# A change to a kernel

A Trainium2 kernel in Tile. Each change is traced through the code before it is run; then its result is given, and at the end why.

## The inputs

From the reference program:

~~~python
D_MODEL = 1024
BATCH = 1
SEQ = 128
DEPTH = 2
DEC_BATCH = 1
DEC_SEQ = 256
PAST_LEN = 128
GRID_W = 64
N_MIXERS = 2
N_ATTN_LAYERS = (DEPTH + 1) // 2
N_SSM_LAYERS = DEPTH // 2
N_MOD = 9
D_FF = 2816
MLA_HEADS = 16
Q_LORA = 512
KV_LORA = 256
QK_NOPE = 64
QK_ROPE = 32
V_HEAD = 64
QK_HEAD = QK_NOPE + QK_ROPE
MLA_IN = Q_LORA + KV_LORA + QK_ROPE
CACHE_DIM = KV_LORA + QK_ROPE
ROPE_BASE = 10000.0
Q_BLOCK = 128
SSM_EXPAND = 2
D_INNER = SSM_EXPAND * D_MODEL
SSM_HEADDIM = 64
SSM_HEADS = D_INNER // SSM_HEADDIM
SSM_GROUPS = 4
D_STATE = 128
CONV_W = 5
CONV_DIM = D_INNER + 2 * SSM_GROUPS * D_STATE
SSM_IN = D_INNER + CONV_DIM + 2 * SSM_HEADS
CHUNK = 128
EPS = 1e-6
kernel_name = 'hybrid_mla_ssd_prefix_diffusion_step'
~~~

The reference program's inputs, by name, type and shape:

~~~text
x_prompt: float32 [1, 128, 1024]
x_sample: float32 [1, 256, 1024]
cache_mla: float32 [1, 1, 128, 288]
state_ssm: float32 [1, 1, 2, 32, 64, 128]
c: float32 [1, 1024]
c_ctx: float32 [1024]
mod_w: float32 [2, 1024, 9216]
mod_b: float32 [2, 9216]
norm_g: float32 [2, 3, 1024]
ffn_w_in: float32 [2, 2, 1024, 5632]
ffn_w_out: float32 [2, 2, 2816, 1024]
mla_w_in: float32 [1, 1024, 800]
mla_q_norm: float32 [1, 512]
mla_kv_norm: float32 [1, 256]
mla_wq_b: float32 [1, 512, 1536]
mla_wkv_b: float32 [1, 256, 2048]
mla_wo: float32 [1, 1024, 1024]
ssm_w_in: float32 [1, 1024, 5184]
ssm_conv_w: float32 [1, 5, 3072]
ssm_conv_b: float32 [1, 3072]
ssm_dt_bias: float32 [1, 2, 32]
ssm_a_log: float32 [1, 2, 32]
ssm_d: float32 [1, 2, 32]
ssm_norm_g: float32 [1, 2048]
ssm_w_out: float32 [1, 2048, 1024]
final_norm_g: float32 [1024]
~~~

## The kernel

This version passes the check below.

~~~python
import math
from contextlib import ExitStack
import concourse.bass as bass
import concourse.tile as tile
from concourse import mybir
from concourse._compat import with_exitstack
F32 = mybir.dt.float32
F32R = mybir.dt.float32r
AF = mybir.ActivationFunctionType
ALU = mybir.AluOpType
AX = mybir.AxisListType
P = 128
D = 1024
KT = 8
NCTX = 128
NLAT = 256
NTOK = 384
NX = 386
DFF = 2816
NFF = 22
HEADS = 16
SHEADS = 32
NTAU = 16
EPS = 1e-6
ATT_SCALE = 1.0 / math.sqrt(96.0)
SEGS = ((0, 0, NCTX), (1, NCTX, NTOK))
UNIT = 8
HEAD = 3
FFN_UNITS = 66
N_UNITS = 4 * FFN_UNITS + 27 + 57
MOD_SECS = 18
_CST = {}
_off = 0
for _name, _n in (("modb", 144), ("norm_g", 48), ("final_g", 8), ("q_norm", 4), ("kv_norm", 2),
                  ("conv_w", 120), ("conv_b", 24), ("dt_bias", 1), ("a_log", 1), ("d0", 16), ("d1", 16),
                  ("ssm_g", 16), ("cc", 16)):
    _CST[_name] = (_off, _off + _n)
    _off += _n
N_CST = _off
_TAB = {}
_off = 0
for _name, _n in (("ident", 128), ("ones", 128), ("triu", 128), ("tril", 128), ("sup", 128), ("slo", 128)):
    _TAB[_name] = (_off, _off + _n)
    _off += _n
N_TAB = _off
@with_exitstack
def kernel_body(ctx, tc, xT_d, wstream, mod01, modw, crow_d, cst_d, tab_d, rope_d, ckvT_d, krT_d, h0_d,
                            y_d, cache_d, state_d, keys):
    nc = tc.nc
    mm = nc.tensor.matmul
    tt = nc.vector.tensor_tensor
    stt = nc.vector.scalar_tensor_tensor
    ts = nc.vector.tensor_scalar
    act = nc.scalar.activation
    pers = ctx.enter_context(tc.tile_pool(name="pers", bufs=1, reuse_waits="tile"))
    psum = ctx.enter_context(tc.tile_pool(name="psum", bufs=7, space=bass.MemoryType.PSUM))
    psmod = ctx.enter_context(tc.tile_pool(name="psmod", bufs=1, space=bass.MemoryType.PSUM))
    def bank(name):
        return psum.tile([P, 512], F32, tag="ps", name=name)
    cst = pers.tile([P, N_CST], F32, tag="cst", name="cst")
    tab = pers.tile([P, N_TAB], F32, tag="tab", name="tab")
    xT = pers.tile([P, KT, NTOK], F32, tag="xT", name="xT")
    xh = pers.tile([P, KT, NX], F32R, tag="xh", name="xh")
    xl = pers.tile([P, KT, NX], F32R, tag="xl", name="xl")
    mod = pers.tile([P, 144, 2], F32, tag="mod", name="mod")
    gs = pers.tile([P, KT, 2], F32, tag="gs", name="gs")
    hg = pers.tile([P, KT, 2], F32, tag="hg", name="hg")
    cst32 = pers.tile([P, KT, 32], F32, tag="cst32", name="cst32")
    acc = pers.tile([P, NTOK], F32, tag="acc", name="acc")
    rext = pers.tile([P, NX], F32, tag="rext", name="rext")
    dg = pers.tile([P, NTOK], F32, tag="dg", name="dg")
    def C(name, i=0, n=1):
        a = _CST[name][0] + i
        return cst[:, a:a + n]
    def T(name):
        a, b = _TAB[name]
        return tab[:, a:b]
    nc.sync.dma_start(cst, cst_d)
    nc.vector.memset(cst32, 0.0)
    nc.vector.memset(rext, 1.0)
    raws, his, los = {}, {}, {}
    pos = [0]
    def stream_dma(u):
        if u >= N_UNITS:
            return
        raws[u] = pers.tile([P, 1024], F32, tag="raw", name=f"raw{u}", bufs=4)
        nc.sync.dma_start(raws[u], wstream[u])
    def stream_split(u):
        if u >= N_UNITS:
            return
        his[u] = pers.tile([P, 1024], F32R, tag="whi", name=f"whi{u}", bufs=3)
        los[u] = pers.tile([P, 1024], F32R, tag="wlo", name=f"wlo{u}", bufs=3)
        nc.scalar.copy(his[u], raws[u])
        tt(out=los[u], in0=raws[u], in1=his[u], op=ALU.subtract)
        raws.pop(u)
        stream_dma(u + 4)
    def stream_used(u):
        his.pop(u)
        los.pop(u)
        stream_split(u + 3)
    def wmm(out, key, rh, rl, start, stop):
        u, c = divmod(pos[0], UNIT)
        pos[0] += 1
        keys.append(key)
        wh, wl = his[u][:, c * P:(c + 1) * P], los[u][:, c * P:(c + 1) * P]
        mm(out, wl, rh, start=start, stop=False)
        mm(out, wh, rl, start=False, stop=False)
        mm(out, wh, rh, start=False, stop=stop)
        if c == UNIT - 1:
            stream_used(u)
    def mod_round(r, pool):
        raw = pool.tile([P, KT, 512], F32, tag="mod01", name=f"mod01_{r}", bufs=4)
        for i in range(4):
            nc.sync.dma_start(raw[:, 2 * i:2 * i + 2, :], mod01[r][:, 2 * i:2 * i + 2, :])
        def run():
            ks = slice(2 * r, 2 * r + 2)
            ps = psmod.tile([P, 512], F32, tag="psmod", name=f"psmod_{r}")
            for kt in range(KT):
                g = kt % 4
                mm(ps[32 * g:32 * g + 32, :], cst32[:, kt, :], raw[:, kt, :], start=(kt < 4), stop=(kt >= 4),
                   tile_position=(0, 32 * g))
            sb = pool.tile([P, 512], F32, tag="modsb", name=f"modsb_{r}", bufs=2)
            nc.scalar.copy(sb, ps)
            yield
            pt = bank("modT")
            for q in range(4):
                nc.tensor.transpose(pt[:, q * P:(q + 1) * P], sb[:, q * P:(q + 1) * P], T("ident"))
            red = pool.tile([P, 4, 2], F32, tag="modred", name=f"modred_{r}", bufs=2)
            nc.vector.tensor_reduce(out=red, in_=pt.rearrange("p (b g z) -> p b z g", b=4, g=4)[:, :, 0:2, :],
                                    axis=AX.X, op=ALU.add)
            dst = mod[:, 0:2 * KT, :].rearrange("p (c k) s -> p c k s", c=2)
            mb = C("modb", 0, 2 * KT).rearrange("p (c k) -> p c k", c=2)
            for i in range(2):
                tt(out=dst[:, :, ks, i], in0=red[:, :, i].rearrange("p (c k) -> p c k", c=2), in1=mb[:, :, ks], op=ALU.add)
            prep_scale(0, 0, ks)
            prep_shift(0, 0, ks)
            for kt in (2 * r, 2 * r + 1):
                prep_x(kt)
            yield
        return run()
    silu_d = tc.dram_tile([2, 1024], F32, name="silu_d")
    def mod_steps(a, b, pool, junk):
        raw, steps = {}, []
        if a == b:
            return steps
        crow = pool.tile([P, 2, 1024], F32, tag="crow", name="crow")
        def load(n):
            if a + n < b:
                raw[n] = pool.tile([P, 1024], F32, tag="modraw", name=f"modraw{n}", bufs=2)
                nc.sync.dma_start(raw[n], modw[(a + n) // KT - 2, (a + n) % KT])
        def begin():
            for n in range(2):
                load(n)
            nc.gpsimd.dma_start(crow, silu_d.partition_broadcast(P))
        def step(n, s):
            j = a + n
            nc.vector.tensor_tensor_reduce(out=junk(), in0=raw[n], in1=crow[:, s, :], scale=1.0, scalar=C("modb", j),
                                           op0=ALU.mult, op1=ALU.add, accum_out=mod[:, j, s:s + 1])
            if s:
                raw.pop(n)
                load(n + 2)
        for n in range(b - a):
            for s in range(2):
                steps.append((1, lambda n=n, s=s: step(n, s)))
        steps.insert(0, (0, begin))
        return steps
    class Fill:
        def __init__(self, steps, slots, skip=0):
            self.steps, self.slots, self.at, self.done = list(steps), slots - skip, -skip, 0
            self.total = sum(w for w, _ in steps)
        def __call__(self, rest=False):
            self.at += 1
            upto = self.total * self.at / self.slots
            while self.steps and (rest or self.done + self.steps[0][0] <= upto + 1e-6):
                w, go = self.steps.pop(0)
                go()
                self.done += w
    def sec(layer, s):
        a = (layer * 9 + s) * KT
        return mod[:, a:a + KT, :]
    def rstd(sq, inv_n, out):
        ps = bank("rs")
        for c in range(3):
            mm(ps[:, c:c + 1], sq[:, c * P:(c + 1) * P], T("ones")[:, 0:1], start=True, stop=True)
        v, r, w = (pers.tile([P, 3], F32, tag=f"rs{i}", name=f"rs{i}", bufs=2) for i in range(3))
        ts(out=v, in0=ps[:, 0:3], scalar1=inv_n, scalar2=EPS, op0=ALU.mult, op1=ALU.add)
        act(r, v, AF.Sqrt)
        nc.vector.reciprocal(r, r)
        stt(out=w, in0=r, scalar=-0.5, op0=ALU.mult, in1=r, op1=ALU.mult)
        tt(out=w, in0=w, in1=v, op=ALU.mult)
        stt(out=r, in0=w, scalar=1.5, op0=ALU.add, in1=r, op1=ALU.mult)
        for c in range(3):
            ts(out=dg[:, c * P:(c + 1) * P], in0=T("ident"), scalar1=r[:, c:c + 1], scalar2=None, op0=ALU.mult)
        def spread():
            pb = bank("rb")
            mm(pb[:, :NTOK], T("ones"), dg, start=True, stop=True)
            nc.scalar.copy(out, pb[:, :NTOK])
        return spread
    def prep_scale(layer, sub, ks=slice(0, KT)):
        sc = sec(layer, 3 * sub + 1)
        g = C("norm_g", (layer * 3 + sub) * KT, KT)
        for s in range(2):
            stt(out=gs[:, ks, s], in0=sc[:, ks, s], scalar=1.0, op0=ALU.add, in1=g[:, ks], op1=ALU.mult)
    def prep_shift(layer, sub, ks=slice(0, KT)):
        sh = sec(layer, 3 * sub)[:, ks]
        nc.scalar.copy(xh[:, ks, NTOK:NX], sh)
        tt(out=xl[:, ks, NTOK:NX], in0=sh, in1=xh[:, ks, NTOK:NX], op=ALU.subtract)
    def prep_x(kt):
        for s, a, b in SEGS:
            act(xh[:, kt, a:b], xT[:, kt, a:b], AF.Copy, scale=gs[:, kt, s:s + 1])
        for s, a, b in SEGS:
            stt(out=xl[:, kt, a:b], in0=xT[:, kt, a:b], scalar=gs[:, kt, s:s + 1], op0=ALU.mult,
                in1=xh[:, kt, a:b], op1=ALU.subtract)
    def square(kt, first, room=None):
        if first:
            act(acc, xT[:, kt, :], AF.Square)
        else:
            sq = pers.tile([P, NTOK], F32, tag="sq", name=f"sq{kt}", bufs=2) if room is None else room
            act(sq, xT[:, kt, :], AF.Square)
            tt(out=acc, in0=acc, in1=sq, op=ALU.add)
    def norm_stat():
        return rstd(acc, 1.0 / D, rext[:, 0:NTOK])
    def in_first_pair(keyf, m0, m1):
        p0, p1 = bank("in0"), bank("in1")
        spread = None
        for m, ps in ((m0, p0), (m1, p1)):
            for k in range(KT - 1):
                wmm(ps[:, :NX], keyf(m, k), xh[:, k, :], xl[:, k, :], k == 0, False)
            if m == m0:
                spread = norm_stat()
        for m, ps in ((m0, p0), (m1, p1)):
            k = KT - 1
            wmm(ps[:, :NX], keyf(m, k), xh[:, k, :], xl[:, k, :], False, True)
        return p0, p1, spread
    def in_tile(keyf, m):
        ps = bank("in")
        for k in range(KT):
            wmm(ps[:, :NX], keyf(m, k), xh[:, k, :], xl[:, k, :], k == 0, k == KT - 1)
        return ps
    def residual(m, ps, gate, nxt, room=None):
        for s, a, b in SEGS:
            stt(out=xT[:, m, a:b], in0=ps[:, a:b], scalar=gate[:, m, s:s + 1], op0=ALU.mult,
                in1=xT[:, m, a:b], op1=ALU.add)
        if nxt != "final":
            prep_x(m)
        square(m, m == 0, room)
    def next_prep(nxt):
        if nxt != "final":
            prep_scale(*nxt)
            prep_shift(*nxt)
    def ffn_key(layer, which):
        return lambda m, k: ("fi", layer, which, m, k)
    def head_mm(keyf, tiles, k0):
        for m, ps in tiles:
            for k in (k0, k0 + 1):
                wmm(ps[:, :NX], keyf(m, k), xh[:, k, :], xl[:, k, :], k == 0, k == KT - 1)
    def ffn(layer, which, mods, nxt, head=None):
        sub = 0 if which == 0 else 2
        with tc.tile_pool(name=f"ffn{layer}{which}", bufs=1, reuse_waits="tile") as fp:
            ah = fp.tile([P, NFF, NTOK], F32R, tag="ah", name="ah")
            al = fp.tile([P, NFF, NTOK], F32R, tag="al", name="al")
            work = [None]
            steps = mod_steps(mods[0], mods[2], fp, lambda: work[0][:, 0:1024])
            cut = 2 * (mods[1] - mods[0]) + 1
            slots, skip = (2 * (NFF - HEAD) - 1, 0) if head is not None else (2 * NFF - 3, 4)
            fill_in, fill_out = Fill(steps[:cut], slots, skip), Fill(steps[cut:], 4 * KT - 3)
            keyf = ffn_key(layer, which)
            def evac(j, pg, pu):
                w = work[0] = fp.tile([P, 1024 + 2 * NX + NTOK], F32, tag="work", name=f"work{j}", bufs=2)
                g, u, sg = w[:, 1024:1024 + NX], w[:, 1024 + NX:1024 + 2 * NX], w[:, 1024 + 2 * NX:]
                tt(out=g, in0=pg[:, :NX], in1=rext, op=ALU.mult)
                tt(out=u, in0=pu[:, :NX], in1=rext, op=ALU.mult)
                for s, a, b in SEGS:
                    act(sg[:, a:b], g[:, a:b], AF.Silu, bias=g[:, NTOK + s:NTOK + s + 1])
                for s, a, b in SEGS:
                    stt(out=sg[:, a:b], in0=u[:, a:b], scalar=u[:, NTOK + s:NTOK + s + 1], op0=ALU.add,
                        in1=sg[:, a:b], op1=ALU.mult)
                nc.scalar.copy(ah[:, j, :], sg)
                nc.gpsimd.tensor_tensor(out=al[:, j, :], in0=sg, in1=ah[:, j, :], op=ALU.subtract)
            if head is not None:
                head_mm(keyf, head[0:2], KT - 2)
                spread = norm_stat()
                head_mm(keyf, head[2:], KT - 2)
                spread()
                for j in range(HEAD):
                    evac(j, head[2 * j][1], head[2 * j + 1][1])
                first = HEAD
            else:
                pg0, pu0, spread = in_first_pair(keyf, 0, NFF)
                first = 1
            for j in range(first, NFF):
                pg = in_tile(keyf, j)
                fill_in()
                if head is None and j == 1:
                    spread()
                pu = in_tile(keyf, NFF + j)
                if head is None and j == 1:
                    evac(0, pg0, pu0)
                evac(j, pg, pu)
                fill_in()
            fill_in(True)
            gate = sec(layer, 3 * sub + 2)
            ts(out=hg, in0=gate, scalar1=0.5, scalar2=None, op0=ALU.mult)
            next_prep(nxt)
            for m in range(KT):
                ps = bank("fo")
                work[0] = fp.tile([P, 1024 + 2 * NX + NTOK], F32, tag="work", name=f"workout{m}", bufs=2)
                for k in range(NFF):
                    wmm(ps[:, :NTOK], ("fo", layer, which, m, k), ah[:, k, :], al[:, k, :], k == 0, k == NFF - 1)
                    if k in (4, 9, 14, 19):
                        fill_out()
                residual(m, ps, hg, nxt, work[0][:, 1024:1024 + NTOK])
            fill_out(True)
    def mla(mods, nxt):
        layer = 0
        with ExitStack() as st:
            mp = st.enter_context(tc.tile_pool(name="mla", bufs=1, reuse_waits="tile"))
            def keyf(m, k):
                return ("mi", m, k)
            def mt(shape, tag, bufs, dt=F32):
                return mp.tile(shape, dt, tag=tag, name=tag, bufs=bufs)
            def et(shape, tag, bufs):
                return ep.tile(shape, F32, tag=tag, name=tag, bufs=bufs)
            def lt(shape, tag):
                return lp.tile(shape, F32, tag=tag, name=tag, bufs=2)
            ckvh, ckvl = mt([P, 2, 512], "ckvh", 1, F32R), mt([P, 2, 512], "ckvl", 1, F32R)
            qph, qpl = mt([P, 4, NTOK], "qph", 1, F32R), mt([P, 4, NTOK], "qpl", 1, F32R)
            oh, ol = mt([P, KT, NTOK], "oh", 1, F32R), mt([P, KT, NTOK], "ol", 1, F32R)
            kext = [mt([P, 512], f"kext{i}", 1) for i in range(4)]
            vt = mt([P, 4, 1024], "vt", 1)
            rq = mt([P, NTOK], "rqt", 1)
            early = st.enter_context(ExitStack())
            ep = early.enter_context(tc.tile_pool(name="mlaearly", bufs=1, reuse_waits="tile"))
            cck = et([P, 2, NCTX], "cck", 1)
            nc.gpsimd.dma_start(cck, ckvT_d)
            krot = et([P, NTOK], "krot", 1)
            nc.gpsimd.dma_start(rq, rope_d[:, 0])
            nc.gpsimd.dma_start(krot, rope_d[:, 1])
            for i in range(4):
                nc.gpsimd.dma_start(kext[i][64:128, 384:512], krT_d)
            def evac(ps):
                t = et([P, NX], "t", 2)
                tt(out=t, in0=ps[:, :NX], in1=rext, op=ALU.mult)
                return t
            def biased(out, t):
                for s, a, b in SEGS:
                    act(out[:, a:b], t[:, a:b], AF.Identity, bias=t[:, NTOK + s:NTOK + s + 1])
            *pk, spread = in_first_pair(keyf, 4, 5)
            pr = in_tile(keyf, 6)
            spread()
            pq0 = in_tile(keyf, 0)
            nc.scalar.copy(ckvh[:, :, 384:512], cck)
            tt(out=ckvl[:, :, 384:512], in0=cck, in1=ckvh[:, :, 384:512], op=ALU.subtract)
            kva = et([P, 2, NTOK], "kva", 1)
            kacc = et([P, NTOK], "kacc", 1)
            qacc = et([P, NTOK], "qacc", 1)
            kr = et([P, NTOK], "krt", 1)
            def square_into(total, x, first):
                if first:
                    act(total, x, AF.Square)
                else:
                    sq = pers.tile([P, NTOK], F32, tag="sq", name="sqm", bufs=2)
                    act(sq, x, AF.Square)
                    tt(out=total, in0=total, in1=sq, op=ALU.add)
            def q_a(i, ps):
                qa = et([P, NTOK], "qa", 2)
                biased(qa, evac(ps))
                square_into(qacc, qa, i == 0)
                act(qph[:, i, :], qa, AF.Copy, scale=C("q_norm", i))
                stt(out=qpl[:, i, :], in0=qa, scalar=C("q_norm", i), op0=ALU.mult, in1=qph[:, i, :],
                    op1=ALU.subtract)
            def q_mm(pq, h, ks):
                for k in ks:
                    wmm(pq[:, :NTOK], ("q", h, k), qph[:, k, :], qpl[:, k, :], k == 0, k == 3)
            def q_scale(ps):
                q = mt([P, NTOK], "qt", 4)
                tt(out=q, in0=ps[:, :NTOK], in1=rq, op=ALU.mult)
                return q
            for i in range(2):
                biased(kva[:, i, :], evac(pk[i]))
                square_into(kacc, kva[:, i, :], i == 0)
            biased(kr, evac(pr))
            q_a(0, pq0)
            for i in (1, 2):
                q_a(i, in_tile(keyf, i))
            spread = rstd(kacc, 1.0 / 256.0, kacc)
            q_a(3, in_tile(keyf, 3))
            pq = [bank("q"), bank("q")]
            for ks in (range(3), (3,)):
                for h in (0, 1):
                    q_mm(pq[h], h, ks)
            spread()
            for i in range(2):
                stt(out=kva[:, i, :], in0=kva[:, i, :], scalar=C("kv_norm", i), op0=ALU.mult, in1=kacc, op1=ALU.mult)
                nc.scalar.copy(ckvh[:, i, 0:NTOK], kva[:, i, :])
                tt(out=ckvl[:, i, 0:NTOK], in0=kva[:, i, :], in1=ckvh[:, i, 0:NTOK], op=ALU.subtract)
            spread = rstd(qacc, 1.0 / 512.0, qacc)
            nc.gpsimd.dma_start(cache_d[0:256, :].rearrange("(a p) t -> p a t", p=P), kva[:, :, 0:NCTX])
            nc.gpsimd.dma_start(cache_d[256:288, :], kr[0:32, 0:NCTX])
            tt(out=kr, in0=kr, in1=krot, op=ALU.mult)
            nc.vector.tensor_copy(krot[0:64, :], kr[64:128, :])
            tt(out=krot[64:128, :], in0=kr[0:64, :], in1=krot[0:64, :], op=ALU.add)
            for i in range(4):
                nc.gpsimd.tensor_copy(kext[i][64:128, 0:NTOK], krot[64:128, :])
            for h in (2, 3):
                pq.append(bank("q"))
                q_mm(pq[h], h, range(4))
            spread()
            tt(out=rq, in0=qacc, in1=rq, op=ALU.mult)
            for half in range(2):
                u = pos[0] // UNIT
                for c in range(UNIT):
                    keys.append(("v", half, c))
                pos[0] += UNIT
                for g in range(4):
                    ps = bank("v")
                    for k in range(2):
                        sh, sl = ckvh[:, k, g * P:(g + 1) * P], ckvl[:, k, g * P:(g + 1) * P]
                        wh, wl = his[u][:, k * 512:(k + 1) * 512], los[u][:, k * 512:(k + 1) * 512]
                        mm(ps, sh, wl, start=(k == 0), stop=False)
                        mm(ps, sl, wh, start=False, stop=False)
                        mm(ps, sh, wh, start=False, stop=(k == 1))
                    if g % 2:
                        nc.scalar.copy(vt[:, g, half * 512:(half + 1) * 512], ps)
                    else:
                        nc.vector.tensor_copy(vt[:, g, half * 512:(half + 1) * 512], ps)
                stream_used(u)
                if half == 0:
                    qs0 = [q_scale(pq[h]) for h in range(4)]
            def kq(p, qs):
                ps = bank("k")
                for k in range(2):
                    wmm(ps, ("k", p, k), ckvh[:, k, :], ckvl[:, k, :], k == 0, k == 1)
                kb = (2 * p) % 4
                nc.scalar.copy(kext[kb][0:64, :], ps[0:64, :])
                nc.scalar.copy(kext[kb + 1][0:64, :], ps[64:128, :])
                if qs is None:
                    qs = []
                    for h in (0, 1):
                        pqh = bank("q")
                        q_mm(pqh, 2 * p + h, range(4))
                        qs.append(q_scale(pqh))
                return qs
            def scores(h, q):
                kx = kext[h % 4]
                s0, s1 = bank("s0"), bank("s1")
                mm(s0[:, 0:384], q[:, 128:256], kx[:, 128:512], start=True, stop=True)
                mm(s0[:, 384:512], q[:, 0:128], kx[:, 0:128], start=True, stop=True)
                mm(s1[:, 0:384], q[:, 256:384], kx[:, 128:512], start=True, stop=True)
                parts = ((s0[:, 0:384], 0, 384), (s1[:, 0:384], 384, 768), (s0[:, 384:512], 768, 896))
                mx, sm = lt([P, 4], "mx"), lt([P, 4], "sm")
                pt = work[0] = lt([P, 896 + 1024], "p")
                for i, (s, a, b) in enumerate(parts):
                    nc.vector.tensor_reduce(out=mx[:, i:i + 1], in_=s, axis=AX.X, op=ALU.max)
                ts(out=mx[:, 0:3], in0=mx[:, 0:3], scalar1=-ATT_SCALE, scalar2=None, op0=ALU.mult)
                for i, (s, a, b) in enumerate(parts):
                    act(pt[:, a:b], s, AF.Exp, bias=mx[:, i:i + 1], scale=ATT_SCALE, accum_out=sm[:, i:i + 1])
                nc.vector.reciprocal(sm[:, 0:3], sm[:, 0:3])
                for i, (s, a, b) in enumerate(parts):
                    ts(out=pt[:, a:b], in0=pt[:, a:b], scalar1=sm[:, i:i + 1], scalar2=None, op0=ALU.mult)
                return pt
            def transposes(pt):
                ta, tb = bank("ta"), bank("tb")
                for kt in range(3):
                    for qi in range(2):
                        dst = ta[:, kt * 256 + qi * P:kt * 256 + (qi + 1) * P] if kt < 2 else tb[:, qi * P:(qi + 1) * P]
                        nc.tensor.transpose(dst, pt[:, qi * 384 + kt * P:qi * 384 + (kt + 1) * P], T("ident"))
                nc.tensor.transpose(tb[:, 256:384], pt[:, 768:896], T("ident"))
                pT = lt([P, 896], "pT")
                nc.scalar.copy(pT[:, 0:512], ta)
                nc.vector.tensor_copy(pT[:, 512:896], tb[:, 0:384])
                return pT
            def pv(p, pTs):
                ps = bank("pv")
                for i in range(4):
                    for h in range(2):
                        rows = ps[64 * h:64 * h + 64]
                        c = (2 * p + h) * 64
                        if i < 3:
                            mm(rows[:, 128:384], vt[:, i + 1, c:c + 64], pTs[h][:, 256 * i:256 * i + 256],
                               start=(i == 0), stop=(i == 2))
                        else:
                            mm(rows[:, 0:128], vt[:, 0, c:c + 64], pTs[h][:, 768:896], start=True, stop=True)
                nc.scalar.copy(oh[:, p, :], ps[:, 0:NTOK])
                tt(out=ol[:, p, :], in0=ps[:, 0:NTOK], in1=oh[:, p, :], op=ALU.subtract)
            early.close()
            lp = st.enter_context(tc.tile_pool(name="mlaloop", bufs=1, reuse_waits="tile"))
            work = [None]
            fill = Fill(mod_steps(mods[0], mods[1], lp, lambda: work[0][:, 896:]), HEADS // 2 - 1, 1)
            prev = None
            for p in range(HEADS // 2):
                qs = kq(p, qs0[2 * p:2 * p + 2] if p < 2 else None)
                new = []
                pTs = []
                for h in range(2):
                    if prev is not None:
                        pTs.append(transposes(prev[h]))
                    new.append(scores(2 * p + h, qs[h]))
                if prev is not None:
                    pv(p - 1, pTs)
                prev = new
                fill()
            fill(True)
            next_prep(nxt)
            gate = sec(layer, 5)
            pso = [bank(f"wo{m}") for m in range(4)]
            def wo(m, ks):
                for k in ks:
                    wmm(pso[m][:, :NTOK], ("o", m, k), oh[:, k, :], ol[:, k, :], k == 0, k == KT - 1)
            wo(0, range(7))
            pTs = [transposes(prev[h]) for h in range(2)]
            wo(1, range(7))
            pv(HEADS // 2 - 1, pTs)
            wo(2, range(7))
            wo(3, range(7))
            for m in range(4):
                wo(m, (7,))
                residual(m, pso[m], gate, nxt)
            for m in range(4, KT):
                pso.append(bank(f"wo{m}"))
                wo(m, range(KT))
                residual(m, pso[m], gate, nxt)
    def ssm(nxt):
        layer = 1
        outer = ExitStack()
        op_ = outer.enter_context(tc.tile_pool(name="ssmo", bufs=1, reuse_waits="tile"))
        inner = ExitStack()
        yz = op_.tile([P, NTAU, NTOK], F32, tag="yz", name="yz")
        yacc = op_.tile([P, NTOK], F32, tag="yacc", name="yacc")
        dsum = op_.tile([P, NTAU], F32, tag="dsum", name="dsum")
        sp = inner.enter_context(tc.tile_pool(name="ssmi", bufs=1, reuse_waits="tile"))
        cum_d = tc.dram_tile([64, NTOK], F32, name="cum_d")
        ecum_d = tc.dram_tile([64, NLAT], F32, name="ecum_d")
        def mt(shape, tag, bufs=1, dt=F32):
            return sp.tile(shape, dt, tag=tag, name=tag, bufs=bufs)
        def keyf(m, k):
            return ("si", m, k)
        MZ, MX, MB, MC, MDT = 0, 16, 32, 36, 40
        dtt = mt([P, NTOK], "dtt")
        e1, e2, e3 = mt([P, NTOK], "e1"), mt([P, NTOK], "e2"), mt([P, NTOK], "e3")
        ubuf = [mt([P, 390], f"u{i}") for i in range(2)]
        for u in ubuf:
            nc.gpsimd.memset(u, 0.0)
        tt(out=dsum, in0=C("d0", 0, 16), in1=C("d1", 0, 16), op=ALU.add)
        mcol = mt([P, 1], "mcol")
        nc.vector.memset(mcol, 1.0)
        act(mcol[64:128, :], C("a_log")[64:128, :], AF.Exp)
        ts(out=mcol[64:128, :], in0=mcol[64:128, :], scalar1=-1.0, scalar2=None, op0=ALU.mult)
        def evac(ps):
            t = mt([P, NX], "t", 2)
            tt(out=t, in0=ps[:, :NX], in1=rext, op=ALU.mult)
            return t
        nconv = [0]
        def conv(ps, ci, out):
            t = evac(ps)
            u = ubuf[nconv[0] % 2]
            nconv[0] += 1
            for s, a, b in SEGS:
                act(u[:, a + 2 + 2 * s:b + 2 + 2 * s], t[:, a:b], AF.Identity, bias=t[:, NTOK + s:NTOK + s + 1])
            ca = mt([P, NX], "ca", 2)
            act(ca, u[:, 0:NX], AF.Identity, bias=C("conv_b", ci), scale=C("conv_w", ci * 5))
            for k in range(1, 5):
                stt(out=ca, in0=u[:, k:k + NX], scalar=C("conv_w", ci * 5 + k), op0=ALU.mult, in1=ca, op1=ALU.add)
            act(out[:, 0:128], ca[:, 0:128], AF.Silu)
            act(out[:, 128:384], ca[:, 130:386], AF.Silu)
        pdt, pb, spread = in_first_pair(keyf, MDT, MB)
        pc0 = in_tile(keyf, MC)
        spread()
        px0 = in_tile(keyf, MX)
        t = evac(pdt)
        db = mt([P, 2], "db")
        ts(out=db, in0=t[:, NTOK:NX], scalar1=C("dt_bias"), scalar2=None, op0=ALU.add)
        for s, a, b in SEGS:
            ts(out=dtt[:, a:b], in0=t[:, a:b], scalar1=db[:, s:s + 1], scalar2=None, op0=ALU.add)
        stt(out=e1, in0=dtt, scalar=-1.0, op0=ALU.mult, in1=dtt, op1=ALU.max)
        act(e1, e1, AF.Exp, scale=-1.0)
        ts(out=e2, in0=e1, scalar1=1.0, scalar2=None, op0=ALU.add)
        act(e3, e2, AF.Ln)
        stt(out=e2, in0=e2, scalar=-1.0, op0=ALU.add, in1=e1, op1=ALU.subtract)
        ts(out=e1, in0=e1, scalar1=0.5, scalar2=-1.0, op0=ALU.mult, op1=ALU.add)
        tt(out=e2, in0=e2, in1=e1, op=ALU.mult)
        stt(out=dtt, in0=dtt, scalar=0.0, op0=ALU.max, in1=e2, op1=ALU.add)
        tt(out=dtt, in0=dtt, in1=e3, op=ALU.add)
        ts(out=dtt, in0=dtt, scalar1=mcol, scalar2=None, op0=ALU.mult)
        grp = {}
        def group_tiles(g, pbk=None, pck=None):
            bT, cT = mt([P, NTOK], "bT", 2), mt([P, NTOK], "cT", 2)
            conv(in_tile(keyf, MB + g) if pbk is None else pbk, 16 + g, bT)
            conv(in_tile(keyf, MC + g) if pck is None else pck, 20 + g, cT)
            grp[g] = [bT, cT]
        def group_post(g):
            bT, cT = grp[g]
            pt = bank("btok")
            for c in range(3):
                nc.tensor.transpose(pt[:, c * P:(c + 1) * P], bT[:, c * P:(c + 1) * P], T("ident"))
            btok = mt([P, NTOK], "btok", 2)
            nc.scalar.copy(btok, pt[:, 0:NTOK])
            pc = bank("cb")
            for c in range(3):
                mm(pc[:, c * P:(c + 1) * P], bT[:, c * P:(c + 1) * P], cT[:, c * P:(c + 1) * P], start=True, stop=True)
            cb = mt([P, 2, NTOK], "cb", 2)
            for d, name in ((0, "triu"), (1, "tril")):
                for c in range(3):
                    tt(out=cb[:, d, c * P:(c + 1) * P], in0=pc[:, c * P:(c + 1) * P], in1=T(name), op=ALU.mult)
            grp[g] = [bT, cT, btok, cb]
        dtok = mt([P, 3, P], "dtok")
        cumt = mt([P, 3, 64], "cumt")
        dcy = mt([P, 2, 3, 32], "dcy")
        ncum = mt([P, 3, 32], "ncum")
        def dt_post():
            pt = bank("dtT")
            for c in range(3):
                nc.tensor.transpose(pt[:, c * P:(c + 1) * P], dtt[:, c * P:(c + 1) * P], T("ident"))
            nc.vector.tensor_copy(dtok.rearrange("p a b -> p (a b)"), pt[:, 0:NTOK])
            pr = bank("cumr")
            for c in range(3):
                da = dtok[:, c, 64:128]
                mm(pr[0:32, c * P:(c + 1) * P], da[:, 0:32], T("triu"), start=True, stop=True)
                mm(pr[32:64, c * P:(c + 1) * P], da[:, 32:64], T("tril"), start=True, stop=True)
            cumr, ecumr = mt([64, NTOK], "cumr"), mt([64, NLAT], "ecumr")
            nc.vector.tensor_copy(cumr, pr[0:64, 0:NTOK])
            nc.sync.dma_start(cum_d, cumr)
            act(ecumr, pr[0:64, NCTX:NTOK], AF.Exp)
            nc.scalar.dma_start(ecum_d, ecumr)
            pc = bank("cum")
            for d, (incl, rest) in enumerate((("triu", "slo"), ("tril", "sup"))):
                cols = slice(64 + 32 * d, 96 + 32 * d)
                o = 192 + 96 * d
                for c in range(3):
                    mm(pc[:, c * 64 + 32 * d:c * 64 + 32 * d + 32], T(incl), dtok[:, c, cols], start=True, stop=True)
                mm(pc[:, o:o + 32], T(rest), dtok[:, 0, cols], start=True, stop=True)
                mm(pc[:, o + 32:o + 64], T(rest), dtok[:, 1 + d, cols], start=True, stop=True)
                mm(pc[:, o + 64:o + 96], T("ones"), dtok[:, 1 + d, cols], start=True, stop=True)
            nc.vector.tensor_copy(cumt.rearrange("p a b -> p (a b)"), pc[:, 0:192])
            act(dcy.rearrange("p a b c -> p (a b c)"), pc[:, 192:384], AF.Exp)
            for d in range(2):
                for ci, c in enumerate((0, 1 + d)):
                    tt(out=dcy[:, d, ci, :], in0=dcy[:, d, ci, :], in1=dtok[:, c, 32 * d:32 * d + 32], op=ALU.mult)
            ts(out=ncum, in0=cumt[:, :, 32:64], scalar1=-1.0, scalar2=None, op0=ALU.mult)
        xc, bc, h0, cp, xtk, xw, gm = {}, {}, {}, {}, {}, {}, {}
        def loads(*taus):
            for tau in taus:
                bc[tau] = mt([P, 2, 2, NTOK], "bc", 2)
                for d in range(2):
                    src = cum_d[d * 32 + 2 * tau:d * 32 + 2 * tau + 2, :]
                    nc.sync.dma_start(bc[tau][:, d], src.partition_broadcast(P))
            for tau in taus:
                cp[tau] = mt([P, 2, 2, NLAT], "cp", 2)
                for d in range(2):
                    src = ecum_d[d * 32 + 2 * tau:d * 32 + 2 * tau + 2, :]
                    nc.sync.dma_start(cp[tau][:, d], src.partition_broadcast(P))
                h0[tau] = mt([P, 2, P], "h0", 2)
                nc.sync.dma_start(h0[tau], h0_d[:, :, tau * P:(tau + 1) * P])
        def mwork(tau):
            b = bc[tau]
            g = tau // 4
            cT, cb = grp[g][1], grp[g][3]
            for d in range(2):
                for h in range(2):
                    nc.gpsimd.tensor_tensor(out=cp[tau][:, d, h, :], in0=cp[tau][:, d, h, :], in1=cT[:, NCTX:NTOK],
                                            op=ALU.mult)
            for h in range(2):
                i = 2 * tau + h
                for c in range(3):
                    sl = slice(c * P, (c + 1) * P)
                    act(b[:, 1, h, sl], b[:, 1, h, sl], AF.Identity, bias=ncum[:, c, i:i + 1])
                    stt(out=b[:, 0, h, sl], in0=b[:, 0, h, sl], scalar=cumt[:, c, i:i + 1], op0=ALU.subtract,
                        in1=b[:, 1, h, sl], op1=ALU.min)
            act(b[:, 0], b[:, 0], AF.Exp)
            for h in range(2):
                tt(out=gm[tau][:, h, :], in0=b[:, 0, h, :], in1=gm[tau][:, h, :], op=ALU.mult)
        def xtok(tau):
            pt = bank("xt")
            for c in range(3):
                nc.tensor.transpose(pt[:, c * P:(c + 1) * P], xc[tau][:, c * P:(c + 1) * P], T("ident"))
            xt = mt([P, 3, 2, 64], "xtk", 2)
            nc.scalar.copy(xt.rearrange("p a b c -> p (a b c)"), pt[:, 0:NTOK])
            w = mt([P, 2, 2, P], "xw", 2)
            for d in range(2):
                for ci, c in enumerate((0, 1 + d)):
                    nc.gpsimd.tensor_tensor(out=w[:, d, ci, :].rearrange("p (h q) -> p h q", h=2), in0=xt[:, c],
                                            in1=dcy[:, d, ci, 2 * tau:2 * tau + 2].unsqueeze(2).to_broadcast([P, 2, 64]), op=ALU.mult)
            xtk[tau], xw[tau] = xt, w
            cb = grp[tau // 4][3]
            gm[tau] = mt([P, 2, NTOK], "gm", 2)
            for h in range(2):
                i = 2 * tau + h
                nc.gpsimd.tensor_tensor(
                    out=gm[tau][:, h, :].rearrange("p (c i) -> p c i", c=3),
                    in0=cb[:, 0, :].rearrange("p (c i) -> p c i", c=3),
                    in1=dtok[:, :, i:i + 1].to_broadcast([P, 3, P]), op=ALU.mult)
                for c in range(3):
                    sl = slice(c * P, (c + 1) * P)
                    stt(out=gm[tau][:, h, sl], in0=cb[:, 1, sl], scalar=dtok[:, c, 32 + i:33 + i], op0=ALU.mult,
                        in1=gm[tau][:, h, sl], op1=ALU.add)
        def silu_z(pz):
            tz = evac(pz)
            zs = mt([P, NTOK], "zs", 3)
            for s, a, b in SEGS:
                act(zs[:, a:b], tz[:, a:b], AF.Silu, bias=tz[:, NTOK + s:NTOK + s + 1])
            return zs
        def ssd(tau, zs):
            g = tau // 4
            btok = grp[g][2]
            w, xt, h = xw[tau], xtk[tau], h0[tau]
            pst = bank("st")
            for d in range(2):
                for ci, c in enumerate((0, 1 + d)):
                    mm(pst[:, (ci * 2 + d) * P:(ci * 2 + d + 1) * P], btok[:, c * P:(c + 1) * P], w[:, d, ci, :],
                       start=True, stop=True)
            sto = mt([P, 2, P], "sto", 2)
            nc.scalar.copy(sto.rearrange("p a b -> p (a b)"), pst[:, 0:256])
            nc.sync.dma_start(state_d[:, :, tau * P:(tau + 1) * P], sto)
            h1 = mt([P, 2, P], "h1", 2)
            for d in range(2):
                for hh in range(2):
                    i = 2 * tau + hh
                    stt(out=h1[:, d, hh * 64:hh * 64 + 64], in0=h[:, d, hh * 64:hh * 64 + 64],
                        scalar=dcy[:, d, 2, i:i + 1], op0=ALU.mult,
                        in1=pst[:, 256 + d * P + hh * 64:256 + d * P + hh * 64 + 64], op1=ALU.add)
            py = bank("y")
            for c in range(3):
                for hh in range(2):
                    mm(py[64 * hh:64 * hh + 64, c * P:(c + 1) * P], xt[:, c, hh, :], gm[tau][:, hh, c * P:(c + 1) * P],
                       start=(c == 0), stop=False)
            for hs, last in ((h, False), (h1, True)):
                for d in range(2):
                    c = 1 + d if hs is h else 2 - d
                    for hh in range(2):
                        mm(py[64 * hh:64 * hh + 64, c * P:(c + 1) * P], hs[:, d, hh * 64:hh * 64 + 64],
                           cp[tau][:, d, hh, (c - 1) * P:c * P], start=False, stop=(last and d == 1))
            y = mt([P, NTOK], "y", 2)
            stt(out=y, in0=xc[tau], scalar=dsum[:, tau:tau + 1], op0=ALU.mult, in1=py[:, 0:NTOK], op1=ALU.add)
            nc.gpsimd.tensor_tensor(out=yz[:, tau, :], in0=y, in1=zs, op=ALU.mult)
        group_tiles(0, pb, pc0)
        for s in range(NTAU + 2):
            if s >= 2:
                mwork(s - 2)
            if s < NTAU:
                if s % 4 == 0 and s > 0:
                    group_tiles(s // 4)
                xc[s] = mt([P, NTOK], "xc", 4)
                conv(in_tile(keyf, MX + s) if s else px0, s, xc[s])
                if s == 1:
                    z_first = [silu_z(in_tile(keyf, MZ + i)) for i in range(2)]
                    with tc.high_priority(60):
                        dt_post()
                    loads(0, 1)
            if s >= 2:
                zs = z_first[s - 2] if s < 5 else silu_z(in_tile(keyf, MZ + s - 2))
            if 1 <= s <= NTAU:
                if (s - 1) % 4 == 0:
                    group_post((s - 1) // 4)
                xtok(s - 1)
            if s == 2:
                z_first.append(silu_z(in_tile(keyf, MZ + 2)))
            if s >= 2:
                ssd(s - 2, zs)
            if 2 <= s < NTAU:
                loads(s)
        inner.close()
        next_prep(nxt)
        gate = sec(layer, 5)
        yp = outer.enter_context(tc.tile_pool(name="ssmy", bufs=1, reuse_waits="tile"))
        yh, yl = [], []
        for k in range(NTAU):
            yh.append(yp.tile([P, NTOK], F32R, tag=f"yh{k}", name=f"yh{k}"))
            yl.append(yp.tile([P, NTOK], F32R, tag=f"yl{k}", name=f"yl{k}"))
            act(yh[k], yz[:, k, :], AF.Copy, scale=C("ssm_g", k))
            stt(out=yl[k], in0=yz[:, k, :], scalar=C("ssm_g", k), op0=ALU.mult, in1=yh[k], op1=ALU.subtract)
        for k in range(NTAU):
            if k == 0:
                act(yacc, yz[:, k, :], AF.Square)
            else:
                sq = yp.tile([P, NTOK], F32, tag="sqy", name="sqy", bufs=2)
                act(sq, yz[:, k, :], AF.Square)
                nc.gpsimd.tensor_tensor(out=yacc, in0=yacc, in1=sq, op=ALU.add)
        def so(ps, m, ks):
            for k in ks:
                wmm(ps[:, :NTOK], ("so", m, k), yh[k], yl[k], k == 0, k == NTAU - 1)
        def fin(m, ps):
            t = yp.tile([P, NTOK], F32, tag="t", name="tso", bufs=2)
            tt(out=t, in0=ps[:, :NTOK], in1=rext[:, :NTOK], op=ALU.mult)
            residual(m, t, gate, nxt)
        pso = [bank(f"so{m}") for m in range(4)]
        for m in range(4):
            so(pso[m], m, range(14))
            if m == 2:
                spread = rstd(yacc, 1.0 / 2048.0, rext[:, 0:NTOK])
        spread()
        for m in range(4):
            so(pso[m], m, (14, 15))
            fin(m, pso[m])
        for m in range(4, KT):
            ps = bank(f"so{m}")
            so(ps, m, range(NTAU))
            fin(m, ps)
        outer.close()
    with tc.tile_pool(name="start", bufs=1, reuse_waits="tile") as sp0:
        def load_x(r):
            nc.sync.dma_start(xT[:, 2 * r:2 * r + 2, :], xT_d[:, 2 * r:2 * r + 2, :])
        runs = [mod_round(0, sp0)]
        nc.sync.dma_start(tab[:, 0:256], tab_d[:, 0:256])
        stream_dma(0)
        load_x(0)
        stream_dma(1)
        runs.append(mod_round(1, sp0))
        load_x(1)
        stream_dma(2)
        stream_dma(3)
        runs.append(mod_round(2, sp0))
        load_x(2)
        crow = sp0.tile([2, 1024], F32, tag="crow2", name="crow2")
        nc.gpsimd.dma_start(crow, crow_d)
        act(cst32[:, :, 0:2], C("cc", 0, 16).rearrange("p (k s) -> p k s", s=2), AF.Silu)
        head = [(m + j, bank("in")) for j in range(HEAD) for m in (0, NFF)]
        key0 = ffn_key(0, 0)
        next(runs[0])
        act(crow, crow, AF.Silu)
        nc.gpsimd.dma_start(silu_d, crow)
        next(runs[0])
        stream_split(0)
        runs.append(mod_round(3, sp0))
        load_x(3)
        for u in (1, 2):
            stream_split(u)
        for r in (1, 2, 3):
            next(runs[r])
            head_mm(key0, head[:1], 2 * r - 2)
            next(runs[r])
            head_mm(key0, head[1:], 2 * r - 2)
            for kt in ((2 * r - 2, 2 * r - 1) if r < 3 else (4, 5, 6, 7)):
                square(kt, kt == 0)
    ffn(0, 0, (16, 40, 56), (0, 1), head)
    mla((56, 64), (0, 2))
    nc.gpsimd.dma_start(tab[:, 256:N_TAB], tab_d[:, 256:N_TAB])
    ffn(0, 1, (64, 88, 104), (1, 0))
    ffn(1, 0, (104, 128, 144), (1, 1))
    ssm((1, 2))
    ffn(1, 1, (144, 144, 144), "final")
    assert pos[0] == N_UNITS * UNIT, (pos[0], N_UNITS * UNIT)
    rstd(acc, 1.0 / D, rext[:, 0:NTOK])()
    for kt in range(KT):
        act(xT[:, kt, :], xT[:, kt, :], AF.Copy, scale=C("final_g", kt))
        eng = nc.gpsimd if kt in (1, 4, 6) else nc.vector
        eng.tensor_tensor(out=xT[:, kt, :], in0=xT[:, kt, :], in1=rext[:, 0:NTOK], op=ALU.mult)
        (nc.sync if kt % 2 else nc.scalar).dma_start(y_d[kt], xT[:, kt, :])
def _weights(inputs, keys):
    import numpy as np
    fi, fo = np.asarray(inputs["ffn_w_in"]), np.asarray(inputs["ffn_w_out"])
    mi, wq = np.asarray(inputs["mla_w_in"])[0], np.asarray(inputs["mla_wq_b"])[0]
    wkv, wo = np.asarray(inputs["mla_wkv_b"])[0], np.asarray(inputs["mla_wo"])[0]
    si, so = np.asarray(inputs["ssm_w_in"])[0], np.asarray(inputs["ssm_w_out"])[0]
    swap = [i ^ 8 for i in range(32)]
    kr = [768 + i for i in range(32)] * 2 + [768 + i for i in swap] * 2
    out = np.empty((N_UNITS, P, 1024), np.float32)
    out[...] = 0
    def rows(k):
        return slice(k * P, (k + 1) * P)
    for t, key in enumerate(keys):
        u, c = divmod(t, UNIT)
        kind = key[0]
        if kind == "fi":
            _, l, i, m, k = key
            src = fi[l, i, rows(k), rows(m)]
        elif kind == "fo":
            _, l, i, m, k = key
            src = fo[l, i, rows(k), rows(m)]
        elif kind == "mi":
            _, m, k = key
            src = mi[rows(k), rows(m)] if m < 6 else mi[rows(k)][:, kr]
        elif kind == "v":
            _, half, cc = key
            k, q = divmod(cc, 4)
            h = half * 8 + q * 2
            src = np.concatenate([wkv[rows(k), j * 128 + 64:j * 128 + 128] for j in (h, h + 1)], axis=1)
        elif kind == "k":
            _, p, k = key
            src = np.concatenate([wkv[rows(k), j * 128:j * 128 + 64] for j in (2 * p, 2 * p + 1)], axis=1)
        elif kind == "q":
            _, h, k = key
            cols = [h * 96 + i for i in range(96)] + [h * 96 + 64 + i for i in swap]
            src = wq[rows(k)][:, cols]
        elif kind == "o":
            _, m, k = key
            src = wo[rows(k), rows(m)]
        elif kind == "si":
            _, m, k = key
            src = si[rows(k), rows(m)] if m < 40 else np.concatenate([si[rows(k), 5120:5184]] * 2, axis=1)
        else:
            _, m, k = key
            src = so[rows(k), rows(m)]
        out[u, :, c * P:(c + 1) * P] = src
    return out
def _tables():
    import numpy as np
    tab = np.zeros((P, N_TAB), np.float32)
    i = np.arange(P)
    tab[:, 0:128] = np.eye(P)
    tab[:, 128:256] = 1.0
    tab[:, 256:384] = i[:, None] <= i[None, :]
    tab[:, 384:512] = i[:, None] >= i[None, :]
    tab[:, 512:640] = i[:, None] < i[None, :]
    tab[:, 640:768] = i[:, None] > i[None, :]
    t = np.arange(NLAT)
    freqs = (1.0 / (np.float32(10000.0) ** (np.arange(0, 16, 2, dtype=np.float32) / np.float32(16)))).astype(np.float32)
    cos, sin = np.ones((32, NTOK), np.float32), np.zeros((32, NTOK), np.float32)
    for j in range(32):
        ax, half, f = j // 16, (j // 8) % 2, j % 8
        pos = (t // 64 if ax == 0 else t % 64).astype(np.float32)
        ang = pos * freqs[f]
        cos[j, NCTX:] = np.cos(ang)
        sin[j, NCTX:] = np.sin(ang) if half else -np.sin(ang)
    rope = np.zeros((P, 2, NTOK), np.float32)
    rq, kr = rope[:, 0], rope[:, 1]
    rq[0:64] = 1.0
    rq[64:96] = cos
    rq[96:128] = sin
    kr[0:32] = kr[32:64] = cos
    kr[64:96] = kr[96:128] = sin
    return tab, rope
def _constants(a):
    import numpy as np
    def cols(v):
        return np.asarray(v).reshape(-1, P).T
    cw = np.asarray(a["ssm_conv_w"])[0].reshape(5, 24, P).transpose(2, 1, 0).reshape(P, 120)
    dtb = np.asarray(a["ssm_dt_bias"])[0].reshape(64)
    alog = np.asarray(a["ssm_a_log"])[0].reshape(64)
    d = np.asarray(a["ssm_d"])[0]
    cc = np.stack([cols(a["c_ctx"]), cols(a["c"])], axis=2).reshape(P, 16)
    parts = [cols(a["mod_b"]), cols(a["norm_g"]), cols(a["final_norm_g"]), cols(a["mla_q_norm"]), cols(a["mla_kv_norm"]),
             cw, cols(a["ssm_conv_b"]), np.concatenate([dtb, dtb])[:, None], np.concatenate([alog, alog])[:, None],
             cols(np.repeat(d[0], 64)), cols(np.repeat(d[1], 64)), cols(a["ssm_norm_g"]), cc]
    return np.concatenate(parts, axis=1)
_OUTS = [((8, 128, 384), "float32"), ((288, 128), "float32"), ((128, 2, 2048), "float32")]
def kernel(**inputs):
    import numpy as np
    import concourse.bacc as _bacc
    from concourse.bass_utils import run_bass_kernel_spmd as _run
    a = {k: np.asarray(v) for k, v in inputs.items()}
    x = np.concatenate([a["x_prompt"][0], a["x_sample"][0]], axis=0)
    cache = a["cache_mla"][0, 0]
    mw = np.concatenate([a["mod_w"][0], a["mod_w"][1]], axis=1)
    host = {
        "xT": x.T.reshape(KT, P, NTOK).transpose(1, 0, 2),
        "w": None,
        "mod01": mw[:, 0:2048].reshape(KT, P, 2, 4, 256).transpose(3, 1, 0, 2, 4).reshape(4, P, KT, 512),
        "modw": mw.T.reshape(MOD_SECS, KT, P, 1024)[2:],
        "crow": np.stack([a["c_ctx"].reshape(D), a["c"].reshape(D)]),
        "cst": _constants(a),
        "tab": _tables()[0],
        "rope": _tables()[1],
        "ckvT": cache[:, :256].T.reshape(2, P, NCTX).transpose(1, 0, 2),
        "krT": np.concatenate([cache[:, 256:].T] * 2, axis=0),
        "h0": a["state_ssm"][0, 0].transpose(3, 0, 1, 2).reshape(P, 2, 2048),
    }
    nc = _bacc.Bacc("TRN2", target_bir_lowering=False, num_devices=1)
    args = []
    for name, v in host.items():
        shape = (N_UNITS, P, 1024) if v is None else v.shape
        args.append(nc.dram_tensor(f"in_{name}_dram", shape, F32, kind="ExternalInput").ap())
    for i, (shape, _) in enumerate(_OUTS):
        args.append(nc.dram_tensor(f"out_{i}_dram", shape, F32, kind="ExternalOutput").ap())
    keys = []
    with tile.TileContext(nc) as tc:
        kernel_body(tc, *args, keys)
    host["w"] = _weights(a, keys)
    arrays = {f"in_{name}_dram": np.ascontiguousarray(v) for name, v in host.items()}
    r = _run(nc, [arrays], core_ids=[0])
    y, cache_o, state_o = (np.asarray(r.results[0][f"out_{i}_dram"]) for i in range(3))
    y = np.ascontiguousarray(y.reshape(D, NTOK).T)
    return (
        np.ascontiguousarray(y[:NCTX])[None],
        np.ascontiguousarray(y[NCTX:])[None],
        np.ascontiguousarray(cache_o.T)[None, None],
        np.ascontiguousarray(state_o.reshape(P, 2, SHEADS, 64).transpose(1, 2, 3, 0))[None, None],
    )
~~~

## The check

Each version is built for the chip and then run in the instruction-level simulator with its race detector on. The run must end, and the outputs must be finite and agree with the reference within bounds. A version can fail by a data race, a semaphore race, a deadlock, NaN or inf, wrong values, a read of memory that it has not written, or a refusal by the build. The simulator fills memory that was never written with NaN and refuses most reads of bytes that still belong to an earlier tile. Tile gives a tile its slot at its first write; tiles of one tag take their slots in the order in which the code first writes them, while other ready work may be reordered; a deadlock over slots is found when the kernel is built.

## Change 1, to the kernel above

~~~diff
--- before.py
+++ after.py
@@ -834,8 +834,8 @@
     ffn(0, 0, (16, 40, 56), (0, 1), head)
     mla((56, 64), (0, 2))
     nc.gpsimd.dma_start(tab[:, 256:N_TAB], tab_d[:, 256:N_TAB])
-    ffn(0, 1, (64, 88, 104), (1, 0))
-    ffn(1, 0, (104, 128, 144), (1, 1))
+    ffn(0, 1, (64, 90, 106), (1, 0))
+    ffn(1, 0, (106, 130, 144), (1, 1))
     ssm((1, 2))
     ffn(1, 1, (144, 144, 144), "final")
     assert pos[0] == N_UNITS * UNIT, (pos[0], N_UNITS * UNIT)
~~~

### Trace

1. The single hunk alters two calls.
- `ffn(0, 1, ...)`: `mods` goes from (64, 88, 104) to (64, 90, 106).
- `ffn(1, 0, ...)`: `mods` goes from (104, 128, 144) to (106, 130, 144).
- Touched: columns j of the persistent tile `mod` [P, 144, 2], the `modraw` tag (bufs=2), `crow`, the `work` junk area, `cut`, and the two `Fill` objects. No shape, pool size or weight key changes.

2. Meaning of `mods`. `steps = mod_steps(mods[0], mods[2], ...)` writes `accum_out=mod[:, j, s:s + 1]` for j in [mods[0], mods[2]). `cut = 2 * (mods[1] - mods[0]) + 1` gives begin plus columns [mods[0], mods[1]) to `fill_in`, the remainder to `fill_out`. `fill_in(True)` drains before `gate` and `next_prep(nxt)`; `fill_out(True)` drains at the end of the function.

3. Is any column left out or written twice? New ranges: 0–15 (start), 16–55 (ffn(0,0)), 56–63 (mla), 64–105 (ffn(0,1)), 106–143 (ffn(1,0)). They join without gap or overlap. Split: ffn(0,1) fill_in 64–89 (cut 53), fill_out 90–105; ffn(1,0) fill_in 106–129 (cut 49), fill_out 130–143.

4. Readers in ffn(0,1), layer 0, sub 2. `sec` starts at `(layer * 9 + s) * KT`. The gate is `sec(0, 8)` = 64–71. `next_prep((1, 0))` reads `sec(1, 1)` = 80–87 and `sec(1, 0)` = 72–79. All fall in 64–89, traced by `fill_in(True)` ahead of these reads.

5. Readers in ffn(1,0), layer 1, sub 0. Gate `sec(1, 2)` = 88–95: 88–89 come from the previous call's fill_in, 90–95 from its fill_out. `next_prep((1, 1))` reads `sec(1, 4)` = 104–111 and `sec(1, 3)` = 96–103. Do columns 104 and 105, moved out of this call, still have a writer? They are n = 40, 41 of ffn(0,1)'s steps, traced at the latest by its `fill_out(True)`. Columns 106–111 are the first six of this call's fill_in. Every one precedes the read.

6. Later readers. `ssm`: `next_prep((1, 2))` reads `sec(1, 7)` = 128–135 and `sec(1, 6)` = 120–127; gate `sec(1, 5)` = 112–119. ffn(1,1): gate `sec(1, 8)` = 136–143. All come after ffn(1,0)'s `fill_out(True)`.

7. Source index with a start that is not a multiple of 8. `modw[(a + n) // KT - 2, (a + n) % KT]` uses the absolute column, as does `C("modb", j)` with `j = a + n`. For a = 106: n = 0 gives [11, 2]; n = 20 (j = 126) gives [13, 6]; n = 37 (j = 143) gives [15, 7], the last entry of the 16×8 array. For a = 64: j = 105 gives [11, 1]. Host-side, `mw.T.reshape(MOD_SECS, KT, P, 1024)[2:]` entry [11, 2] is block 13·8+2 = 106, matching j.

8. Pacing of fill_in. With `head` None, slots = 41 and skip = 4, so `self.slots` = 37 and `at` starts at −4. The loop j = 1..21 makes 42 calls. Calls 1–3 have negative `upto`; call 4 (second call of j = 2) has `upto` = 0 and runs `begin`. Could a step call `junk()` while `work[0]` is None? `evac(0, ...)` sets it at j = 1, and the first step runs at call 5 (`upto` = 52/37 = 1.4, one step). Call 23 has at = 19, upto 26.7; call 41 has at = 37, upto 52, emptying the list. ffn(1,0) keeps total 48.

9. Pacing of fill_out. Slots 29, 32 calls. ffn(0,1) keeps total 32; ffn(1,0) drops to 28, so call 1 (upto 0.97) runs nothing and call 29 finishes. Junk goes to `work[0][:, 0:1024]`, disjoint from the room at `1024:1024 + NTOK`; repeated junk writes are ordered by Tile's dependency tracking.

10. Can the slots deadlock? `modraw`: `load(n + 2)` is traced only after `step(n, 1)`, the last reader of the slot it takes. That step needs `raw[n]`, `crow` and a `work` tile. During fill_in, that tile has already been written by `evac`. In fill_out, `workout{m}` needs the slot of the tile two earlier, whose users are all traced before it. From the third on, a `modraw` load on the sync queue waits for its slot on a vector step traced earlier, and weight loads likewise wait on earlier splits. Each wait points backward in trace order, so no cycle forms from the denser interleaving. The cut is odd, so no s = 0/1 pair straddles the boundary.

11. Weighing. Coverage is complete, the arithmetic per column is identical, and memory use is unchanged. The riskiest moved access is ffn(1,0)'s `prep_scale` reading `mod` columns 104–105, closed by `fill_out(True)` in ffn(0,1). The scheduler's reordering under the new pacing is a small remaining uncertainty. The version should pass.

Verdict before the run: it passes the check (chance of passing: 96 in 100).

### Result

The version passed the check.

## Why change 1 passed

A near version read memory that it had not written, or went out of bounds:

~~~text
RuntimeError: Attempt to read data for sbuf tensor mod_69 (id: 11) accessed memory that's partially uninitialized
~~~

From that version to this one:

~~~diff
--- before.py
+++ after.py
@@ -833,8 +833,8 @@
                 square(kt, kt == 0)
     ffn(0, 0, (16, 40, 56), (0, 1), head)
-    mla((56, 62), (0, 2))
+    mla((56, 64), (0, 2))
     nc.gpsimd.dma_start(tab[:, 256:N_TAB], tab_d[:, 256:N_TAB])
-    ffn(0, 1, (62, 86, 102), (1, 0))
-    ffn(1, 0, (102, 128, 144), (1, 1))
+    ffn(0, 1, (64, 90, 106), (1, 0))
+    ffn(1, 0, (106, 130, 144), (1, 1))
     ssm((1, 2))
     ffn(1, 1, (144, 144, 144), "final")
~~~

The rule comes from the code: a column of `mod` must be written by a step traced before its first reader. In `ffn`, `cut = 2 * (mods[1] - mods[0]) + 1` and `fill_in(True)` trace columns below `mods[1]` ahead of `next_prep(nxt)`. Of the two changed calls, the tighter is ffn(0,1): `prep_scale` reads `sec(1, 1)` = 80–87, so `mods[1]` must be at least 88; 90 satisfies it. ffn(1,0) reads up to 111 with `mods[1]` = 130. The change moves columns 88–89, 104–105 and 128–129 earlier, none later, and the ranges still join at 106.

The near version breaks the rule twice. With `mla((56, 62), (0, 2))`, `fill(True)` stops at column 61, and `next_prep((0, 2))` reads `sec(0, 7)` = 56–63; columns 62–63 are written only in the following `ffn`. With `(62, 86, 102)`, `fill_in` stops at 85 while 80–87 is read. The message names `mod_69` as partially uninitialized but no columns; the `mla` read comes first in the code and is likely the one reported. The passing version has neither fault. On a chip, those reads would take stale SBUF contents (not run).

The trace in hindsight. Steps 3 to 6 decided it: they matched every reader of `mod` from ffn(0,1) on to a writer traced earlier (the `mla` read of 56–63, which the change leaves alone, was not examined), step 4 testing the bound (80–87 inside 64–89) that the near version's 86 misses. Step 10's "Each wait points backward in trace order, so no cycle forms" rested on assumed scheduler behaviour; the successful build settles that doubt, and the passing run settles the reordering doubt in step 11, for this version. Step 11 named columns 104–105 as riskiest, though they moved earlier; the narrowest margin at a moved boundary was 80–87 against `mods[1]` = 90.

To carry over. When the boundaries of deferred writes into a shared table are shifted between phases, list each reader's column range and check that it lies below the boundary drained before that reader, not just that the ranges join without a gap.
